# A change to a kernel

A Trainium2 kernel in raw Bass. Each change is traced through the code before it is run; then its result is given, and at the end why.

## The inputs

From the reference program:

~~~python
D_MODEL = 1024
BATCH = 1
SEQ = 2048
DEPTH = 1
DEC_BATCH = 8
DEC_SEQ = 4
PAST_LEN = 2048
PAGE_SIZE = 128
CHUNK = 128
A_GROUPS = 4
A_WIDTH = D_MODEL // 2
A_GROUP_DIM = A_WIDTH // A_GROUPS
HEAD_DIM = 64
B_HEADS = (D_MODEL // 2) // HEAD_DIM
B_KV_HEADS = 2
B_GROUP = B_HEADS // B_KV_HEADS
WINDOW = 128
ROPE_THETA = 10000.0
N_BRANCH = 2
N_GROUPS = 4
EXPERTS_PER_GROUP = 8
N_EXPERTS = N_GROUPS * EXPERTS_PER_GROUP
TOP_K = 2
EXPERT_HIDDEN = D_MODEL // 4
MOE_BLOCK = 128
EPS = 1e-6
Q_WIDTH = B_HEADS * HEAD_DIM
KV_WIDTH = B_KV_HEADS * HEAD_DIM
PROJ_SPLITS = [A_WIDTH, 2 * A_WIDTH, 2 * A_WIDTH + Q_WIDTH, 2 * A_WIDTH + Q_WIDTH + KV_WIDTH, 2 * A_WIDTH + Q_WIDTH + 2 * KV_WIDTH]
PROJ_COLS = 2 * A_WIDTH + Q_WIDTH + 2 * KV_WIDTH + N_BRANCH * D_MODEL
kernel_name = "gated_parallel_chunkmlp_swa_hmoe_step"
_drawn_inputs = setup_inputs
def setup_inputs(seed: int = 0) -> dict:
    key = jax.random.key(seed)
    ks = jax.random.split(key, 32)
    f32 = jnp.float32
    def nrm(k, shape, scale=1.0):
        return jax.random.normal(k, shape, f32) * scale
    L = DEPTH
    D = D_MODEL
    cw = min(WINDOW, PAST_LEN)
    return {
        'x_prompt': nrm(ks[0], (BATCH, SEQ, D)),
        'x_sample': nrm(ks[1], (DEC_BATCH, DEC_SEQ, D)),
        'cache_k': nrm(ks[2], (L, DEC_BATCH, cw, B_KV_HEADS, HEAD_DIM)),
        'cache_v': nrm(ks[3], (L, DEC_BATCH, cw, B_KV_HEADS, HEAD_DIM)),
        'c_prompt': nrm(ks[4], (BATCH, D)),
        'c_sample': nrm(ks[5], (DEC_BATCH, D)),
        'w_ada': nrm(ks[6], (L, D, 6 * D), 0.5 * D ** -0.5),
        'b_ada': nrm(ks[7], (L, 6 * D), 0.02),
        'norm1_g': 1.0 + nrm(ks[8], (L, D), 0.02),
        'w_in': nrm(ks[9], (L, D, PROJ_COLS), D ** -0.5),
        'ln_v_g': 1.0 + nrm(ks[10], (L, A_WIDTH), 0.02),
        'ln_v_b': nrm(ks[11], (L, A_WIDTH), 0.02),
        'w_s': nrm(ks[12], (L, A_GROUPS, CHUNK, CHUNK), CHUNK ** -0.5),
        'b_s': 1.0 + nrm(ks[13], (L, A_GROUPS, CHUNK), 0.02),
        'attn_sinks': nrm(ks[14], (L, B_HEADS), 0.5),
        'w_pa': nrm(ks[15], (L, A_WIDTH, D), A_WIDTH ** -0.5),
        'w_pb': nrm(ks[16], (L, Q_WIDTH, D), Q_WIDTH ** -0.5),
        'w_o': nrm(ks[17], (L, D, D), D ** -0.5),
        'norm2_g': 1.0 + nrm(ks[18], (L, D), 0.02),
        'w_rg': nrm(ks[19], (L, D, N_GROUPS), D ** -0.5),
        'b_rg': nrm(ks[20], (L, N_GROUPS), 0.01),
        'w_re': nrm(ks[21], (L, D, N_EXPERTS), D ** -0.5),
        'b_re': nrm(ks[22], (L, N_EXPERTS), 0.01),
        'w_gate': nrm(ks[23], (L, N_EXPERTS, D, EXPERT_HIDDEN), D ** -0.5),
        'w_up': nrm(ks[24], (L, N_EXPERTS, D, EXPERT_HIDDEN), D ** -0.5),
        'w_down': nrm(ks[25], (L, N_EXPERTS, EXPERT_HIDDEN, D), EXPERT_HIDDEN ** -0.5),
        'normf_g': 1.0 + nrm(ks[26], (D,), 0.02),
    }
def setup_inputs(seed=0):
    import zlib
    import numpy as np
    out = dict(_drawn_inputs(seed))
    spreads = {}
    factors = {'cache_k': 2.884,
     'norm1_g': 2.69,
     'ln_v_g': 2.686,
     'ln_v_b': 2.755,
     'b_s': 8.0,
     'attn_sinks': 63.882,
     'norm2_g': 5.338,
     'b_rg': 8.0,
     'b_re': 8.0,
     'normf_g': 7.669}
    for name, (base, spread) in spreads.items():
        noise = np.random.default_rng([zlib.crc32(name.encode()), seed]).standard_normal(out[name].shape)
        drawn = base * np.exp(spread * noise) if base else spread * noise
        out[name] = __import__('jax').numpy.asarray(drawn.astype(out[name].dtype))
    for name, factor in factors.items():
        out[name] = (out[name] * factor).astype(out[name].dtype)
    return out
~~~

## The kernel

This version passes the check below. Parts that the changes do not touch are left out, as marked.

~~~python
from contextlib import ExitStack
import numpy as np
import concourse.bass as bass
from concourse import mybir
F32 = mybir.dt.float32
F32R = mybir.dt.float32r
I32 = mybir.dt.int32
U32 = mybir.dt.uint32
ALU = mybir.AluOpType
ACT = mybir.ActivationFunctionType
AX_X = mybir.AxisListType.X
P = 128
D = 1024
KD = D // P
SEQ = 2048
PAST = 2048
DEC_B, DEC_T = 8, 4
MS = DEC_B * DEC_T
NT = SEQ // P
# ... lines 20 to 22 left out
HD = 64
NH = 8
NKV = 2
NC = NH // NKV
# ... lines 27 to 32 left out
MIX_COLS = 2 * AW + NH * HD + 2 * NKV * HD
# ... lines 34 to 97 left out
            wa = [weights_a.enter_context(nc.sbuf_tensor(f"w_mix_{x}", [P, KD, MIX_COLS], F32R)) for x in ("hi", "lo")]
# ... lines 99 to 102 left out
def tools(nc, ctx):
    def sb(name, shape, dt=F32):
        return ctx.enter_context(nc.sbuf_tensor(name, shape, dt))
# ... lines 106 to 110 left out
    def sem(name):
        used.append(nc.alloc_semaphore(name))
        return used[-1]
# ... lines 114 to 119 left out
def condition(nc, a, s, kept, wa):
# ... lines 121 to 123 left out
    BUFS = 4
    with ExitStack() as ctx:
        sb, sem = tools(nc, ctx)
# ... lines 127 to 134 left out
        raw = sb("w_mix_raw", [P, 2, MIX_COLS])
        c_in, ident_in, b_in, raw_in0, raw_in1 = [sem(n) for n in ("c_in", "ident_in", "b_ada_in", "raw_in0", "raw_in1")]
        w_in, raw_in = [sem(f"w_ada_in{n}") for n in range(BUFS)], (raw_in0, raw_in1)
# ... lines 138 to 142 left out
        def _(sp):
# ... lines 144 to 158 left out
        def _(pool):
            for k in range(KD):
                if k >= 2:
                    pool.wait_ge(lo_ready, k - 1)
                pool.dma_start(raw[:, k % 2, :], a["w_in"][0, k * P:(k + 1) * P, 0:MIX_COLS]).then_inc(raw_in[k % 2], 16)
        @block.scalar
        def _(act):
            act.wait_ge(c_in, 32)
            nc.scalar.activation(c_tanh[:, :], c_rows[:, :], ACT.Tanh, scale=0.5).then_inc(tanhed, 1)
            for k in range(KD):
                act.wait_ge(raw_in[k % 2], 16 * (k // 2 + 1))
                nc.scalar.copy(wa[0][:, k, :], raw[:, k % 2, :]).then_inc(hi_ready, 1)
        @block.vector
        def _(dve):
# ... lines 173 to 179 left out
            for n in range(NCH):
                dve.wait_ge(hi_ready, n + 1)
                nc.vector.tensor_tensor(wa[1][:, n, :], raw[:, n % 2, :], wa[0][:, n, :].bitcast(F32),
                                        ALU.subtract).then_inc(lo_ready, 1)
# ... lines 184 to 191 left out
        def _(pe):
# ... lines 193 to 207 left out
def three(pe, out, left, right, first=True, last=True):
# ... lines 209 to 212 left out
def sweep_mixers(nc, a, s, kept, wa, outs):
    k_prompt, v_prompt, k_sample, v_sample, chunk_v = outs[2:]
    with ExitStack() as ctx:
        sb, sem = tools(nc, ctx)
        ps = banks(nc, ctx, "mix")
        x = sb("x_rows", [P, D])
        hT = [sb(f"hT_{n}", [P, KD, P], F32R) for n in ("hi", "lo")]
# ... lines 220 to 287 left out
        def _(sp):
# ... lines 289 to 358 left out
            for t, src in ((ck, "cache_k"), (cv, "cache_v")):
                sp.dma_start(t, a[src][0].rearrange("b r g d -> r b (g d)")).then_inc(cache_in, 16)
# ... lines 361 to 389 left out
        def _(pool):
# ... lines 391 to 422 left out
        def _(act):
# ... lines 424 to 426 left out
            def high(i, m, first=False):
# ... lines 428 to 431 left out
                for n in range(2):
                    last = nc.scalar.copy(hT[0][:, 4 * n:4 * n + 4, 0:m],
                                          ps[n][:, :].rearrange("p (k m) -> p k m", m=P)[:, :, 0:m])
                last.then_inc(hi_ready, 1)
            def keep_k(i):
                act.wait_ge(scored, i + 1)
                nc.scalar.copy(kT[:, 0, :], kT[:, 1, :]).then_inc(k_moved, 1)
            def keep_v(i, first):
                if not first:
                    act.wait_ge(pv_done, i)
                nc.scalar.copy(vv[:, 0, :], vv[:, 1, :]).then_inc(v_moved, 1)
                act.wait_ge(v_moved, i * 2 + 1)
                nc.scalar.copy(vv[:, 1, :], vv[:, 2, :]).then_inc(v_moved, 1)
            def back_probs(i):
                act.wait_ge(p_turned, i + 1)
                for n in (6, 7):
                    last = nc.scalar.copy(pT[:, 4 * n - 16:4 * n - 12, :], ps[n][:, :].rearrange("p (k m) -> p k m", m=P))
                last.then_inc(pT_a, 1)
            def back_out(i):
# ... lines 451 to 453 left out
                nc.scalar.copy(obT[:, 0, :], ps[4][:, :]).then_inc(obT_hi, 1)
            def values(i, m, first):
# ... lines 456 to 458 left out
                nc.scalar.copy(vv[0:m, 2, :], ps[2][0:m, 128:256]).then_inc(vb_ready, 1)
# ... lines 460 to 462 left out
            def turned(i, m, first):
                act.wait_ge(qk_turned, i + 1)
                nc.scalar.copy(qT[:, :, 0:m], ps[0][:, :].rearrange("p (k m) -> p k m", m=P)[:, :, 0:m]).then_inc(qT_ready, 1)
                if not first:
                    act.wait_ge(k_moved, i)
                nc.scalar.copy(kT[:, 1, 0:m], ps[1][:, 0:m]).then_inc(kT_ready, 1)
# ... lines 469 to 473 left out
            def out_a(i, m, first):
# ... lines 475 to 477 left out
                view = lambda t: t.rearrange("p (k m) -> p k m", m=P)[:, :, 0:m]
                nc.scalar.copy(view(oaT[:, 0, :]), view(ps[2][:, :])).then_inc(oaT_hi, 1)
            def softmax(i):
                for h in range(NH):
                    act.wait_ge(maxed, i * 2 + 1 + h // 4)
                    last = nc.scalar.activation(sc[:, h, :], sc[:, h, :], ACT.Exp, scale=HD ** -0.5,
                                                bias=tiny[:, 16 + h:17 + h], accum_out=tiny[:, 32 + h:33 + h])
                last = nc.scalar.activation(tiny[:, 40:48], tiny[:, 24:32], ACT.Exp).then_inc(probs, 1)
            def tile(i, first=False, m_next=P):
                values(i, P, first)
                gelu_v(i, P)
                if not first:
                    back_probs(i - 1)
                turned(i, P, first)
                if first:
                    act.wait_ge(ws_turned, 1)
                    nc.scalar.copy(wsT[:, :, :], ps[6][:, :].rearrange("p (g i) -> p g i", i=P)).then_inc(wsT_ready, 1)
                    nc.scalar.copy(wsT_s[:, :, :], ps[7][0:MS, 0:4 * MS].rearrange("p (g i) -> p g i", i=MS)).then_inc(wsT_ready, 1)
                else:
                    back_out(i - 1)
                keep_v(i, first)
                gelu_u(i, P, first)
                high(i + 1, m_next)
                out_a(i, P, first)
                softmax(i)
                keep_k(i)
# ... lines 504 to 523 left out
            for j in range(2):
                nc.scalar.activation(s_rows[:, j, :], s_rows[:, j, :], ACT.Exp, scale=HD ** -0.5,
# ... lines 526 to 529 left out
            nc.scalar.copy(obT[:, 0, :].rearrange("p (k m) -> p k m", m=P)[:, :, 0:MS], obT_f).then_inc(obT_hi, 1)
        @block.vector
        def _(dve):
# ... lines 533 to 538 left out
            def low(i, m):
                dve.wait_ge(hi_ready, i + 1)
                for n in range(2):
                    last = nc.vector.tensor_tensor(hT[1][:, 4 * n:4 * n + 4, 0:m],
                                                   ps[n][:, :].rearrange("p (k m) -> p k m", m=P)[:, :, 0:m],
                                                   hT[0][:, 4 * n:4 * n + 4, 0:m].bitcast(F32), ALU.subtract)
                last.then_inc(lo_ready, 1)
            def rotary(i, m, src, heads, done):
                w = heads * HD
                r3 = lambda t: t[0:m, 0:w].rearrange("p (h d) -> p h d", d=HD)
                co = rope[0:m, 0:HD].unsqueeze(1).to_broadcast([m, heads, HD])
                si = rope[0:m, HD:HD + HALF].unsqueeze(1).to_broadcast([m, heads, HALF])
                so = rope[0:m, HD + HALF:2 * HD].unsqueeze(1).to_broadcast([m, heads, HALF])
                nc.vector.tensor_tensor(r3(t1), r3(src), co, ALU.mult)
                nc.vector.tensor_tensor(r3(t2)[:, :, 0:HALF], r3(src)[:, :, HALF:HD], si, ALU.mult)
                nc.vector.tensor_tensor(r3(t2)[:, :, HALF:HD], r3(src)[:, :, 0:HALF], so, ALU.mult).then_inc(done, 1)
                dve.wait_ge(done, i + 1)
# ... lines 556 to 569 left out
            def norm_v(i, m, c, between=None):
# ... lines 571 to 576 left out
                nc.vector.tensor_scalar(v[0:m, :], v[0:m, :], stats[0:m, 6:7], tiny[0:m, 4:5], ALU.subtract, ALU.mult).then_inc(d_front, 1)
# ... lines 578 to 592 left out
            def low_a(i, m):
                dve.wait_ge(oaT_hi, i + 1)
                view = lambda t: t.rearrange("p (k m) -> p k m", m=P)[:, :, 0:m]
                nc.vector.tensor_tensor(view(oaT[:, 1, :]), view(ps[2][:, :]), view(oaT[:, 0, :]).bitcast(F32),
                                        ALU.subtract).then_inc(oaT_lo, 1)
            def softmax(i, mask_i, half):
# ... lines 599 to 611 left out
                nc.vector.scalar_tensor_tensor(out=at(8), in0=at(8), scalar=HD ** -0.5, in1=sink[:, heads],
# ... lines 613 to 615 left out
                nc.vector.tensor_tensor(at(24), sink[:, heads], at(8), ALU.subtract).then_inc(maxed, 1)
# ... lines 617 to 633 left out
            def low_b(i):
                dve.wait_ge(obT_hi, i + 1)
                nc.vector.tensor_tensor(obT[:, 1, :], ps[4][:, :], obT[:, 0, :].bitcast(F32), ALU.subtract).then_inc(obT_lo, 1)
            def tile(i, mask_i, first=False, m_next=P, g_next=mod):
                c = queries(i, P)
                if not first:
                    sums(i - 1)
                keys(i, P, c)
                norm_v(i, P, c, None if first else lambda: back_probs(i - 1))
                norm(i + 1, m_next, g_next)
                if not first:
                    low_b(i - 1)
                out_a(i, P, bs)
                low(i + 1, m_next)
                softmax(i, mask_i, 0)
                low_a(i, P)
                softmax(i, mask_i, 1)
# ... lines 651 to 683 left out
            nc.vector.scalar_tensor_tensor(out=tiny[:, 8:10], in0=tiny[:, 8:10], scalar=HD ** -0.5, in1=sink_s[:, :],
# ... lines 685 to 699 left out
            for g in range(NKV):
                src = ps[6][0:HD, g * P:(g + 1) * P].rearrange("p (b c t) -> p c b t", b=DEC_B, c=NC)
                last = nc.vector.tensor_copy(obT_f[g * HD:(g + 1) * HD, :, :].rearrange("p c (b t) -> p c b t", t=DEC_T), src)
            last.then_inc(smp_out, 1)
            dve.wait_ge(obT_hi, S + 1)
            view = lambda t: t.rearrange("p (k m) -> p k m", m=P)[:, :, 0:MS]
            nc.vector.tensor_tensor(view(obT[:, 1, :]), obT_f, view(obT[:, 0, :]).bitcast(F32), ALU.subtract).then_inc(obT_lo, 1)
        @block.tensor
        def _(pe):
            ident = kept["ident"]
            def turn(out, src, m=P):
                return nc.tensor.transpose(out, src, ident[0:m, 0:m])
# ... lines 712 to 724 left out
            def tile(i, m, first=False):
# ... lines 726 to 756 left out
                if not first:
# ... lines 758 to 760 left out
                    for j in range(2):
                        for g in range(NKV):
                            heads = pT[:, 2 * NC * g:2 * NC * (g + 1), :].rearrange("p (h j) q -> p h j q", j=2)[:, :, j, :]
                            last = nc.tensor.matmul(ps[4][g * HD:(g + 1) * HD, :].rearrange("p (h q) -> p h q", h=NC),
                                                    vv[:, j, g * HD:(g + 1) * HD], heads, start=(j == 0), stop=(j == 1))
# ... lines 766 to 774 left out
            def scores(i, first):
# ... lines 776 to 779 left out
                for h in (0, 4, 1, 5, 2, 6, 3, 7):
                    g, c = h // NC, h % NC
                    last = nc.tensor.matmul(ps[4 + h // 2][:, (h % 2) * 2 * P:(h % 2 + 1) * 2 * P],
                                            qT[g * HD:(g + 1) * HD, c, :],
                                            kT[g * HD:(g + 1) * HD, :, :].rearrange("p j k -> p (j k)"), start=True, stop=True)
# ... lines 785 to 816 left out
            for b in range(DEC_B):
                for g in range(NKV):
                    at = slice(g * P + b * 16, g * P + (b + 1) * 16)
                    rows = slice(g * HD, (g + 1) * HD)
# ... lines 821 to 838 left out
            for b in range(DEC_B):
                for g in range(NKV):
                    at = slice(g * P + b * 16, g * P + (b + 1) * 16)
                    cols = slice(g * HD, (g + 1) * HD)
                    nc.tensor.matmul(ps[6][0:HD, at], cv[:, b, cols], pT_s[:, at], start=True, stop=False)
                    last = nc.tensor.matmul(ps[6][0:HD, at], v_new[:, b, cols], pT2_s[:, at], start=False, stop=True)
            last.then_inc(smp_scored, 1)
def view(t, m, n):
    return t.rearrange("p (k m) -> p k m", m=P)[:, 0:n, 0:m]
def sweep_gate_a(nc, a, s, kept):
    with ExitStack() as ctx:
# ... lines 850 to 856 stand in the diff
        ma = sb("ma_rows", [P, 2, D])
# ... lines 858 to 860 left out
        wc = [sb(f"w_ada_part{n}", [P, 4, 512]) for n in range(2)]
# ... lines 862 to 869 stand in the diff
        stored_ma, stored_pb = (sem("ga_st_ma0"), sem("ga_st_ma1")), (sem("ga_st_pb0"), sem("ga_st_pb1"))
        wc_in, c_ready, ada_done = (sem("ga_wc_in0"), sem("ga_wc_in1")), sem("ga_c_now"), sem("ga_ada")
# ... lines 872 to 874 left out
        def slices():
            for k in range(KD):
                yield a["w_in"][0, k * P:(k + 1) * P, GATE_A:GATE_A + D]
            for k in range(4):
                yield a["w_pa"][0, k * P:(k + 1) * P, :]
        @block.sync
        def _(sp):
            def load_h(i, par, m):
                src = s["hT"][bass.ds(i, 1), :, :].rearrange("o p c -> p (o c)")
                sp.dma_start(view(hb[:, par, :], m, 16).bitcast(F32), view(src, m, 16)).then_inc(tile_in[par], 16)
            def load_o(i, par, m):
                for n in range(2):
                    src = s["oT"][bass.ds(i, 1), n, :, :].rearrange("o p c -> p (o c)")
                    sp.dma_start(view(ob[:, par, n, :], m, 8).bitcast(F32), view(src, m, 8)).then_inc(tile_in[par], 16)
            def load(i, par, m, before):
                sp.wait_ge(pb_done, before)
                load_h(i, par, m)
                load_o(i, par, m)
            def load_ada(k, half, done=None):
                if done is not None:
# ... lines 895 to 916 stand in the diff
            scale2 = slice(32 * PARTS.index(SCALE2), 32 * PARTS.index(SCALE2) + R)
# ... lines 918 to 929 left out
        def _(pool):
            def store(i, par, m):
                pool.wait_ge(ma_ready, i + 1)
                pool.dma_start(s["ma"][bass.ds(i * P, m), :], ma[0:m, par, :]).then_inc(stored_ma[par], 16)
# ... lines 934 to 941 left out
                pool.wait_ge(stored_pb[par], 16 * (NT // 2 + 1 - par))
# ... lines 943 to 950 stand in the diff
                    act.wait_ge(ma_ready, i)
                for n in range(2):
                    last = nc.scalar.activation(tg[0:m, n * 512:(n + 1) * 512], ps[n][0:m, :], ACT.Tanh, scale=0.5)
                last.then_inc(tanhed, 1)
                act.wait_ge(pb_done, i + 1)
                if second is not None:
                    act.wait_ge(stored_pb[par], second)
                for n in range(2):
                    last = nc.scalar.copy(pb[0:m, par, n * 512:(n + 1) * 512], ps[4 + n][0:m, :])
                last.then_inc(pb_ready, 1)
# ... lines 961 to 966 left out
        @block.vector
# ... lines 968 to 975 stand in the diff
                nc.vector.tensor_copy(c_now[half][:, :], kept["c_t"][:, bass.ds(k, 1), :].rearrange("p o r -> p (o r)")).then_inc(c_ready, 1)
            def tile(i, par, m, second):
                dve.wait_ge(tanhed, i + 1)
                dve.wait_ge(pa_done, i + 1)
                if second is not None:
                    dve.wait_ge(stored_ma[par], second)
                for n in range(2):
                    at = slice(n * 512, (n + 1) * 512)
                    last = nc.vector.scalar_tensor_tensor(out=ma[0:m, par, at], in0=tg[0:m, at], scalar=1.0, in1=ps[2 + n][0:m, :],
                                                          op0=ALU.add, op1=ALU.mult)
                last.then_inc(ma_ready, 1)
# ... lines 987 to 1007 left out
        def _(pe):
            def product(bank, lhs, k0, nk, m, first):
                for k in range(nk):
                    if first:
                        pe.wait_ge(raw_lo, k0 + k + 1)
                    for n in range(2):
                        last = three(nc.tensor, ps[bank + n][0:m, :], (lhs(0, k), lhs(1, k)),
                                     (w[0][:, k0 + k, n * 512:(n + 1) * 512], w[1][:, k0 + k, n * 512:(n + 1) * 512]),
                                     k == 0, k == nk - 1)
                return last
            def tile(i, par, m, landed, first):
                pe.wait_ge(tile_in[par], landed if not first else 16)
                if not first:
                    pe.wait_ge(tanhed, i)
                product(0, lambda h, k: hb[:, par, (h * KD + k) * P:(h * KD + k) * P + m], 0, KD, m, first).then_inc(gated, 1)
                if first:
                    pe.wait_ge(tile_in[par], landed)
                else:
                    pe.wait_ge(ma_ready, i)
                product(2, lambda h, k: ob[:, par, 0, (h * 4 + k) * P:(h * 4 + k) * P + m], KD, 4, m, first).then_inc(pa_done, 1)
                if not first:
                    pe.wait_ge(pb_ready, i)
                product(4, lambda h, k: ob[:, par, 1, (h * 4 + k) * P:(h * 4 + k) * P + m], KD + 4, 4, m, first).then_inc(pb_done, 1)
            def condition(i, half, landed, first=False, last=False):
                pe.wait_ge(wc_in[half], landed)
                pe.wait_ge(c_ready, i + 1)
                for j in range(4):
                    done = nc.tensor.matmul(ps[6 + half][32 * j:32 * j + R, :], c_now[half][:, :], wc[half][:, j, :],
                                            start=first, stop=last, tile_position=(0, 32 * j))
                done.then_inc(ada_done, 1)
            tile(0, 0, P, 48, True)
            condition(0, 0, 16, first=True)
            tile(1, 1, P, 48, False)
            condition(1, 1, 16, first=True)
            with pe.Fori(1, NT // 2 - 1) as p:
                for par in range(2):
                    tile(p * 2 + par, par, P, p * 48 + 48, False)
                    condition(p * 2 + par, par, p * 16 + 16)
            for par in range(2):
                tile(NT - 2 + par, par, P, 48 * (NT // 2), False)
                condition(NT - 2 + par, par, 16 * (NT // 2), last=True)
            tile(NT, 0, MS, 48 * (NT // 2 + 1), False)
def gate_b(nc, a, s, kept, sem, ps, small, ready, early):
# ... lines 1051 to 1057 stand in the diff
        ma = sb("ma_b", [P, D])
        pb = sb("pb_b", [P, D])
        mb = sb("merged", [P, D])
        mT = [sb(f"merged_T_{n}", [P, D], F32R) for n in ("hi", "lo")]
        mods = sb("mod_b", [P, 3, D])
# ... lines 1063 to 1069 stand in the diff
        rb = sb("b_router", [P, N_GROUPS + NE])
        before = sb("before", [P, P])
# ... lines 1072 to 1079 left out
        slots = sb("route_slots", [P, 2], U32)
        rec = sb("slot_record", [P, 2, 3], I32)
# ... lines 1082 to 1088 stand in the diff
        m_turned, mT_hi, mT_lo = sem("gb_m_turned"), sem("gb_mT_hi"), sem("gb_mT_lo")
        x1_step, x1_ready, x1_sumsq, root = sem("gb_x1_step"), sem("gb_x1"), sem("gb_sumsq"), sem("gb_root")
# ... lines 1091 to 1094 left out
        k_step = sem("gb_rank_step")
        filled = sem("gb_filled")
# ... lines 1097 to 1106 stand in the diff
                src = s["hT"][bass.ds(i, 1), :, :].rearrange("o p c -> p (o c)")
                sp.dma_start(view(hb[:, :], m, 16).bitcast(F32), view(src, m, 16)).then_inc(h_in, 16)
            def load_m(i, m, first=False):
                if not first:
                    sp.wait_ge(merged, i)
                sp.dma_start(ma[0:m, :], s["ma"][bass.ds(i * P, m), :]).then_inc(m_in, 16)
                sp.dma_start(pb[0:m, :], s["pb"][bass.ds(i * P, m), :]).then_inc(m_in, 16)
            def load_x(i, m, first=False):
# ... lines 1115 to 1117 left out
                src = a["x_prompt"][0, bass.ds(i * P, P), :] if m == P else a["x_sample"].rearrange("b t d -> (b t) d")
                sp.dma_start(x[0:m, :], src).then_inc(x_in, 16)
            def stores(i, m):
                sp.wait_ge(x1_ready, i + 1)
# ... lines 1122 to 1130 stand in the diff
                cols = slice(part * D, (part + 1) * D)
                sp.dma_start(mods[:, n, :], s["ada"][0:1, cols].to_broadcast([P, D])).then_inc(const_in, 16)
                sp.dma_start(mods_s[:, n, :], s["ada"][1:1 + DEC_B, cols].unsqueeze(1).to_broadcast([DEC_B, DEC_T, D])).then_inc(const_in, 16)
            sp.dma_start(wr[:, :, 0:N_GROUPS], a["w_rg"][0].rearrange("(k p) c -> p k c", p=P)).then_inc(const_in, 16)
            sp.dma_start(wr[:, :, N_GROUPS:], a["w_re"][0].rearrange("(k p) c -> p k c", p=P)).then_inc(const_in, 16)
            sp.dma_start(rb[:, 0:N_GROUPS], a["b_rg"][0:1, :].to_broadcast([P, N_GROUPS])).then_inc(const_in, 16)
# ... lines 1137 to 1145 stand in the diff
                load_m(i + 2, P)
                stores(i, P)
                load_x(i + 1, P)
            load_h(NT, MS)
# ... lines 1150 to 1156 left out
        def on_gpsimd(pool):
# ... lines 1158 to 1182 left out
            rms(NT, MS)
            scatter(NT - 1, P)
# ... lines 1185 to 1192 stand in the diff
                    act.wait_ge(merged, i)
                for n in range(2):
                    last = nc.scalar.activation(tg[0:m, n * 512:(n + 1) * 512], ps[n][0:m, :], ACT.Tanh, scale=0.5)
                last.then_inc(tanhed, 1)
            def split(i, m, first=False):
# ... lines 1198 to 1200 left out
                for n in range(2):
                    last = nc.scalar.copy(view(mT[0][:, n * 512:(n + 1) * 512], m, 4), view(ps[2 + n][:, :], m, 4))
                last.then_inc(mT_hi, 1)
            def square(i, m):
# ... lines 1205 to 1208 left out
                nc.scalar.activation(h2[0:m, :], x[0:m, :], ACT.Square, accum_out=tb[0:m, 0:1]).then_inc(x1_sumsq, 1)
            def h2_out(i, m):
# ... lines 1211 to 1213 left out
                for n in range(2):
                    last = nc.scalar.copy(view(h2T[:, n * 512:(n + 1) * 512], m, 4), view(ps[4 + n][:, :], m, 4))
# ... lines 1216 to 1221 left out
            gate(0, P, True)
            split(0, P, True)
            gate(1, P)
            act.wait_ge(filled, 32)
            def frame(i, m=P, m1=P, m2=P, first=False):
# ... lines 1227 to 1231 left out
                if m2:
                    gate(i + 2, m2)
# ... lines 1234 to 1239 left out
            frame(NT, m=MS, m1=0, m2=0)
            route(NT, MS)
# ... lines 1242 to 1249 stand in the diff
                nc.vector.tensor_scalar(mods[:, 0, :], mods[:, 0, :], 0.5, None, ALU.mult).then_inc(gate1_halved, 1)
                nc.vector.tensor_scalar(mods_s[:, 0, :], mods_s[:, 0, :], 0.5, None, ALU.mult).then_inc(gate1_halved, 1)
                nc.vector.tensor_copy(idf[:, :], small[:, 40:41]).then_inc(gate1_halved, 1)
                dve.wait_ge(gate1_halved, 3)
            def gate(i, m, first=False):
# ... lines 1255 to 1261 left out
                nc.vector.tensor_tensor(mb[0:m, :], tg[0:m, :], ma[0:m, :], ALU.add).then_inc(merged, 1)
            def split(i, m):
                dve.wait_ge(mT_hi, i + 1)
                for n in range(2):
                    at = slice(n * 512, (n + 1) * 512)
                    last = nc.vector.tensor_tensor(view(mT[1][:, at], m, 4), view(ps[2 + n][:, :], m, 4), view(mT[0][:, at], m, 4).bitcast(F32), ALU.subtract)
                last.then_inc(mT_lo, 1)
            def residual(i, m, g):
                dve.wait_ge(o_done, i + 1)
                dve.wait_ge(x_in, i * 16 + 16)
                for n in range(2):
                    at = slice(n * 512, (n + 1) * 512)
                    last = nc.vector.tensor_tensor(xo[0:m, at], ps[6 + n][0:m, :], g[0:m, 0, at], ALU.mult)
                last.then_inc(x1_step, 1)
                dve.wait_ge(x1_step, i + 1)
                nc.vector.tensor_tensor(x[0:m, :], x[0:m, :], xo[0:m, :], ALU.add).then_inc(x1_ready, 1)
            def norm(i, m, g):
                dve.wait_ge(root, i + 1)
                nc.vector.scalar_tensor_tensor(out=h2[0:m, :], in0=x[0:m, :], scalar=tb[0:m, 2:3], in1=g[0:m, 1, :],
                                               op0=ALU.mult, op1=ALU.mult).then_inc(h2_step, 1)
                dve.wait_ge(h2_step, i + 1)
                nc.vector.tensor_tensor(h2[0:m, :], h2[0:m, :], g[0:m, 2, :], ALU.add).then_inc(h2_ready, 1)
            def route(i, m):
# ... lines 1285 to 1296 left out
                nc.vector.tensor_scalar(r[0:m, 40:44], lg, gm, None, ALU.subtract).then_inc(g_diff, 1)
# ... lines 1298 to 1306 left out
                nc.vector.tensor_tensor(r[0:m, 49:50], r[0:m, 105:106], r[0:m, 104:105], ALU.subtract).then_inc(v_diff, 1)
# ... lines 1308 to 1345 left out
            gate(0, P, True)
            split(0, P)
            gate(1, P)
            constants_ready()
            residual(0, P, mods)
            def frame(i, m=P, m1=P, m2=P, first=False):
# ... lines 1352 to 1356 left out
                if m2:
                    gate(i + 2, m2)
# ... lines 1359 to 1370 left out
        def on_tensor(pe):
            ident = kept["ident"]
            def product(bank, lhs, k0, m, first=False):
                for k in range(KD):
                    if first:
                        pe.wait_ge(raw_lo, k0 + k + 1)
# ... lines 1377 to 1381 left out
            def gate(i, m, first=False):
# ... lines 1383 to 1385 left out
                product(0, lambda h, k: hb[:, (h * KD + k) * P:(h * KD + k) * P + m], 0, m, first).then_inc(gated, 1)
            def turn(i, m, src, bank, done):
                for k in range(KD):
                    last = nc.tensor.transpose(ps[bank + k // 4][:, (k % 4) * P:(k % 4) * P + m], src[0:m, k * P:(k + 1) * P], ident[0:m, 0:m])
                last.then_inc(done, 1)
            def turn_m(i, m):
# ... lines 1392 to 1394 left out
                turn(i, m, mb, 2, m_turned)
# ... lines 1396 to 1401 left out
            def turn_h2(i, m):
# ... lines 1403 to 1405 left out
                turn(i, m, h2, 4, h2_turned)
# ... lines 1407 to 1418 left out
            gate(0, P, True)
            turn_m(0, P)
            gate(1, P)
            out(0, P, True)
            turn_m(1, P)
            def frame(i, m=P, m1=P, m2=P, first=False):
                if m2:
                    gate(i + 2, m2)
# ... lines 1427 to 1446 left out
def load_gate_up(sp, a, ring, e, slot, done):
    ww = ring[:, slot * GU:(slot + 1) * GU].rearrange("p (k c) -> p k c", k=KD)
    one = lambda t: t[0, bass.ds(e, 1), :, :].rearrange("o (k p) h -> p (o k) h", p=P)
    sp.dma_start(ww[:, :, 0:EH], one(a["w_gate"])).then_inc(done, 16)
    sp.dma_start(ww[:, :, EH:], one(a["w_up"])).then_inc(done, 16)
def load_down(sp, a, ring, e, slot, done):
    ww = ring[:, slot * DOWN:(slot + 1) * DOWN].rearrange("p (k c) -> p k c", k=2)
    sp.dma_start(ww, a["w_down"][0, bass.ds(e, 1), :, :].rearrange("o (k p) d -> p (o k) d", p=P)).then_inc(done, 16)
def list_blocks(nc, kept, sb, sem, ps, small, ready):
# ... lines 1456 to 1465 left out
    def on_vector(dve):
# ... lines 1467 to 1486 left out
        step(nc.vector.tensor_tensor(f[:, 3:4], number, f[:, 1:2], ALU.subtract))
# ... lines 1488 to 1490 left out
        step(nc.vector.tensor_scalar(rest[:, :], ends_i[0:1, NE - 1:NE], 1, None, ALU.subtract))
# ... lines 1492 to 1505 left out
def experts(nc, a, s, kept, sb, sem, ps, ring, downs, listing, ready, outs):
# ... lines 1507 to 1509 left out
    xT = [[sb(f"gathered_T{n}_{part}", [P, KD, P], F32R) for part in ("hi", "lo")] for n in range(2)]
# ... lines 1511 to 1522 left out
    w_hi, w_lo = sem("e_w_hi"), sem("e_w_lo")
# ... lines 1524 to 1530 left out
    sumsq, mean, root, done = sem("c_sumsq"), sem("c_mean"), sem("c_root"), sem("c_done")
    xc, (gate, gate_s, gf) = late_rows(ring)
# ... lines 1533 to 1535 left out
    def pairs(sp, i, m):
        src = s["y2"][i * 2 * P:i * 2 * P + 2 * m, :].rearrange("(t k) d -> t k d", k=2)
        sp.dma_start(pair[i % NB][0:m], src).then_inc(g_in[i % NB], 16)
# ... lines 1539 to 1555 left out
    def on_sync(sp):
# ... lines 1557 to 1578 left out
        def expert(g, slot, first=False):
# ... lines 1580 to 1583 left out
            wait_apart(sp, w_lo, last_block(n - RING) * 2, passed)
# ... lines 1585 to 1599 left out
        for n, e in ((0, NE - 4), (1, NE - 2)):
            wait_apart(sp, w_lo, last_block(e) * 2, passed)
# ... lines 1602 to 1604 left out
            if n == 0:
                wait_apart(sp, w_lo, last_block(NE - 3) * 2, passed)
# ... lines 1607 to 1615 left out
        for par in range(2):
# ... lines 1617 to 1628 left out
    def on_gpsimd(pool):
# ... lines 1630 to 1632 left out
        def gather(b, slot, landed, first=False):
            if not first:
                wait_apart(pool, x_turned, b - 1, passed)
            wait_apart(pool, idx_in[slot], landed, passed)
            pool.indirect_dma_start(out=xg[:, slot % 2, :], out_offset=None, in_=s["h2"],
# ... lines 1638 to 1644 left out
        def step(b, slot, landed):
            gather(b + 2, (slot + 2) % 4, landed)
# ... lines 1647 to 1673 left out
    def on_scalar(act):
# ... lines 1675 to 1680 left out
        def turned(b, slot):
# ... lines 1682 to 1685 left out
            for n in range(2):
                last = nc.scalar.copy(xT[par][0][:, 4 * n:4 * n + 4, :], ps[n][:, :].rearrange("p (k m) -> p k m", m=P))
            last.then_inc(xT_hi, 1)
            tokens(b + 4, slot)
        def weights(b, par, parts=(0, 1)):
# ... lines 1691 to 1696 left out
            for n in parts:
                nc.scalar.copy(wg[par][0][:, n * HG:(n + 1) * HG], ring[:, bass.ds(slot * GU + n * HG, HG)]).then_inc(w_hi, 1)
# ... lines 1699 to 1704 left out
        def weigh(b, slot, landed, before):
# ... lines 1706 to 1708 left out
            act.wait_ge(rec_in[slot], landed)
# ... lines 1710 to 1714 left out
        for n in range(2):
            nc.scalar.copy(wg[0][0][:, n * HG:(n + 1) * HG], ring[:, n * HG:(n + 1) * HG]).then_inc(w_hi, 1)
# ... lines 1717 to 1728 left out
        def step(b, slot, landed, before):
# ... lines 1730 to 1734 left out
            weigh(b - 1, (slot - 1) % 4, landed, before)
# ... lines 1736 to 1756 left out
        def store(i, m):
            dst = outs[0][0, i * P:(i + 1) * P, :] if i < NT else outs[1].rearrange("b t d -> (b t) d")
            act.wait_ge(done, i + 1)
# ... lines 1760 to 1770 left out
    def on_vector(dve):
        def turned(b, par):
            dve.wait_ge(xT_hi, b + 1)
            for n in range(2):
                last = nc.vector.tensor_tensor(xT[par][1][:, 4 * n:4 * n + 4, :], ps[n][:, :].rearrange("p (k m) -> p k m", m=P),
                                               xT[par][0][:, 4 * n:4 * n + 4, :].bitcast(F32), ALU.subtract)
            last.then_inc(xT_lo, 1)
        def weights(b, par):
            slot = listed(dve, 0, b)
            for n in range(2):
                at = slice(n * HG, (n + 1) * HG)
                dve.wait_ge(w_hi, b * 2 + 1 + n)
                nc.vector.tensor_tensor(wg[par][1][:, at], ring[:, bass.ds(slot * GU + n * HG, HG)], wg[par][0][:, at].bitcast(F32),
                                        ALU.subtract).then_inc(w_lo, 1)
# ... lines 1785 to 1794 left out
        for n in range(2):
            at = slice(n * HG, (n + 1) * HG)
            dve.wait_ge(w_hi, 1 + n)
            nc.vector.tensor_tensor(wg[0][1][:, at], ring[:, at], wg[0][0][:, at].bitcast(F32), ALU.subtract).then_inc(w_lo, 1)
# ... lines 1799 to 1820 left out
        def norm(i, m):
            dve.wait_ge(root, i + 1)
            nc.vector.scalar_tensor_tensor(out=xc(i, m), in0=xc(i, m), scalar=t[0:m, i % NB, 2:3], in1=gf[0:m, :],
                                           op0=ALU.mult, op1=ALU.mult).then_inc(done, 1)
# ... lines 1825 to 1831 left out
    def on_tensor(pe):
# ... lines 1833 to 1841 left out
        def gate_up(b, par):
            pe.wait_ge(w_lo, b * 2 + 2)
# ... lines 1844 to 1886 left out
        def tile(i, m):
            k = i % NB
            pe.wait_ge(g_in[k], i // NB * 16 + 16)
            if i == 0:
                wait_apart(pe, xT_lo, rest * 2 + 3, passed)
            elif i == 1:
                wait_apart(pe, h_ready, rest * 2 + 2, passed)
            elif i == 2:
                wait_apart(pe, y_out, rest * 2 + 2, passed)
            if i >= NB:
                pe.wait_ge(weighted, i - NB + 1)
            for h in range(2):
                for n in range(2):
                    last = nc.tensor.matmul(ps[2 * k + h][0:m, :], ident[0:m, 0:m], pair[k][0:m, n, h * 512:(h + 1) * 512],
                                            start=(n == 0), stop=(n == 1))
            last.then_inc(paired, 1)
# ... lines 1903 to 1905 left out
def finish(nc, a, s, kept, outs):
    with ExitStack() as ctx:
        sb, sem = tools(nc, ctx)
# ... lines 1909 to 1927 left out
        def _(sp):
# ... lines 1929 to 1931 left out
        def _(pool):
# ... lines 1933 to 1935 left out
        def _(act):
# ... lines 1937 to 1939 left out
        def _(dve):
# ... lines 1941 to 1944 left out
        def _(pe):
# ... lines 1946 to 1961 left out
        a[n.split("_", 1)[1]] = nc.dram_tensor(n, v.shape, mybir.dt.from_np(v.dtype), kind="ExternalInput").ap()
# ... lines 1963 to 1966 left out
~~~

## The check

Each version is built for the chip and then run in the instruction-level simulator with its race detector on. The run must end, and the outputs must be finite and agree with the reference within bounds. A version can fail by a data race, a semaphore race, a deadlock, NaN or inf, wrong values, a read of memory that it has not written, or a refusal by the build. The simulator fills memory that was never written with NaN and refuses most reads of bytes that still belong to an earlier tile.

## Change 1, to the kernel above

~~~diff
--- before.py
+++ after.py
@@ -850,7 +850,10 @@
         sb, sem = tools(nc, ctx)
         ps = banks(nc, ctx, "ga")
         KW = KD + 8
-        w = [sb(f"w_a_{n}", [P, KW, D], F32R) for n in ("hi", "lo")]
+        with nc.sbuf_tensor("w_a_raw", [P, KW, D], F32) as w_raw:
+            pass
+        w_lo, w_hi = [sb(f"w_a_{n}", [P, KW, D], F32R) for n in ("lo", "hi")]
+        w = (w_hi, w_lo)
         hb = sb("h_parts", [P, 2, 2 * D], F32R)
         ob = sb("mixer_parts", [P, 2, 2, 2 * AW], F32R)
         tg = sb("tanh_rows", [P, D])
@@ -862,8 +865,8 @@
         c_now = [sb(f"c_now{n}", [P, R]) for n in range(2)]
         sums = sb("ada_late", [P, D])
         gain = sb("norm2_late", [P, D])
-        raw = (wc[1][:, 0:2, :].rearrange("p a c -> p (a c)"), wc[1][:, 2:4, :].rearrange("p a c -> p (a c)"), ma[:, 0, :], ma[:, 1, :])
-        raw_in, raw_hi, raw_lo = [sem(f"ga_raw_in{n}") for n in range(4)], sem("ga_raw_hi"), sem("ga_raw_lo")
+        raw = lambda k: w_raw[:, k, :]
+        raw_in, raw_hi, raw_lo = [sem(f"ga_raw_in{n}") for n in range(8)], sem("ga_raw_hi"), sem("ga_raw_lo")
         tile_in = (sem("ga_tile_in0"), sem("ga_tile_in1"))
         gated, pa_done, pb_done = sem("ga_gate"), sem("ga_pa"), sem("ga_pb")
         tanhed, ma_ready, pb_ready = sem("ga_tanh"), sem("ga_ma"), sem("ga_pb_rows")
@@ -895,22 +898,23 @@
                     sp.wait_ge(ada_done, done)
                 src = a["w_ada"][0, bass.ds(k * P, P), PARTS[0] * D:].rearrange("p (a c) -> p a c", a=4)
                 sp.dma_start(wc[half][:, :, :], src[:, :, half * 512:(half + 1) * 512]).then_inc(wc_in[half], 16)
-            load_h(0, 0, P)
             for k, src in enumerate(slices()):
-                if k >= 4:
-                    sp.wait_ge(raw_lo, k - 3)
-                sp.dma_start(raw[k % 4], src).then_inc(raw_in[k % 4], 16)
+                if k >= 8:
+                    sp.wait_ge(raw_hi, k - 7)
+                sp.dma_start(raw(k), src).then_inc(raw_in[k % 8], 16)
+                if k == 0:
+                    load_h(0, 0, P)
                 if k == KD:
                     load_o(0, 0, P)
             for c in range(NC):
-                sp.wait_ge(raw_lo, KD + 4 + c - 3)
+                k = KD + 4 + c
+                sp.wait_ge(raw_hi, k - 7)
                 for g in range(NKV):
                     h = g * NC + c
-                    sp.dma_start(raw[c][g * HD:(g + 1) * HD], a["w_pb"][0, h * HD:(h + 1) * HD, :]).then_inc(raw_in[c], 16)
+                    sp.dma_start(raw(k)[g * HD:(g + 1) * HD], a["w_pb"][0, h * HD:(h + 1) * HD, :]).then_inc(raw_in[k % 8], 16)
+            load_h(1, 1, P)
             load_ada(0, 0)
-            load_h(1, 1, P)
             load_o(1, 1, P)
-            sp.wait_ge(raw_lo, KW)
             load_ada(0, 1)
             for j, part in enumerate(PARTS):
                 sp.dma_start(sums[32 * j:32 * j + R, :], a["b_ada"][0:1, part * D:(part + 1) * D].to_broadcast([R, D])).then_inc(bias_in, 16)
@@ -943,8 +947,8 @@
         @block.scalar
         def _(act):
             for k in range(KW):
-                act.wait_ge(raw_in[k % 4], 16 * (k // 4 + 1) + (16 if k >= KD + 4 else 0))
-                nc.scalar.copy(w[0][:, k, :], raw[k % 4]).then_inc(raw_hi, 1)
+                act.wait_ge(raw_in[k % 8], 16 * (k // 8 + 1) + (16 if k >= KD + 4 else 0))
+                nc.scalar.copy(w[0][:, k, :], raw(k)).then_inc(raw_hi, 1)
             def tile(i, par, m, first, second):
                 act.wait_ge(gated, i + 1)
                 if not first:
@@ -968,8 +972,7 @@
         def _(dve):
             for k in range(KW):
                 dve.wait_ge(raw_hi, k + 1)
-                nc.vector.tensor_tensor(w[1][:, k, :], raw[k % 4], w[0][:, k, :].bitcast(F32), ALU.subtract).then_inc(raw_lo, 1)
-            dve.wait_ge(raw_lo, KW)
+                nc.vector.tensor_tensor(w[1][:, k, :], raw(k), w[0][:, k, :].bitcast(F32), ALU.subtract).then_inc(raw_lo, 1)
             def condition(i, k, half, before):
                 if before is not None:
                     wait_apart(dve, ada_done, before, passed)
@@ -1051,7 +1054,12 @@
     with ExitStack() as ctx:
         sb = lambda name, shape, dt=F32: ctx.enter_context(nc.sbuf_tensor(name, shape, dt))
         KW = 2 * KD
-        halves = [[sb(f"w_b_{m}_{n}", [P, KD, D], F32R) for n in ("hi", "lo")] for m in ("gate", "out")]
+        halves, raws = [], []
+        for m in ("gate", "out"):
+            with nc.sbuf_tensor(f"w_b_{m}_raw", [P, KD, D], F32) as w_raw:
+                raws.append(w_raw)
+            w_lo, w_hi = [sb(f"w_b_{m}_{n}", [P, KD, D], F32R) for n in ("lo", "hi")]
+            halves.append((w_hi, w_lo))
         w = lambda part, k: halves[k // KD][part][:, k % KD, :]
         hb = sb("h_parts_b", [P, 2 * D], F32R)
         tg = sb("tanh_b", [P, D])
@@ -1063,7 +1071,7 @@
         x = sb("x_b", [P, D])
         h2 = sb("h2_b", [P, D])
         xo = sb("attn_out", [P, D])
-        raw = (x, xo, mb, h2)
+        raw = lambda k: raws[k // KD][:, k % KD, :]
         h2T = sb("h2_T", [P, D])
         mods_s = sb("mod_b_sample", [MS, 3, D])
         wr = sb("w_router", [P, KD, N_GROUPS + NE])
@@ -1082,7 +1090,7 @@
         idf = sb("token_ids_f", [P, 1])
         o_done, scattered, counted = ready["o_done"], ready["scattered"], ready["counted"]
         stored_x1, stored_h2 = ready["stored_x1"], ready["stored_h2"]
-        raw_in, raw_hi, raw_lo = [sem(f"gb_raw_in{n}") for n in range(4)], sem("gb_raw_hi"), sem("gb_raw_lo")
+        raw_in, raw_hi, raw_lo = [sem(f"gb_raw_in{n}") for n in range(8)], sem("gb_raw_hi"), sem("gb_raw_lo")
         const_in, setup = sem("gb_const"), sem("gb_setup")
         h_in, m_in, x_in = sem("gb_h_in"), sem("gb_m_in"), sem("gb_x_in")
         gated, tanhed, merged = sem("gb_gate"), sem("gb_tanh"), sem("gb_merged")
@@ -1097,10 +1105,10 @@
         passed = sem("gb_waits_passed")
         def on_sync(sp):
             def weights(k):
-                if k >= 4:
-                    sp.wait_ge(raw_lo, k - 3)
+                if k >= 8:
+                    sp.wait_ge(raw_hi, k - 7)
                 src = a["w_in"][0, k * P:(k + 1) * P, GATE_B:GATE_B + D] if k < KD else a["w_o"][0, (k - KD) * P:(k - KD + 1) * P, :]
-                sp.dma_start(raw[k % 4][:, :], src).then_inc(raw_in[k % 4], 16)
+                sp.dma_start(raw(k), src).then_inc(raw_in[k % 8], 16)
             def load_h(i, m, first=False):
                 if not first:
                     sp.wait_ge(gated, i)
@@ -1122,9 +1130,10 @@
                 sp.dma_start(s["x1"][bass.ds(i * P, m), :], x[0:m, :]).then_inc(stored_x1, 16)
                 sp.wait_ge(h2_ready, i + 1)
                 sp.dma_start(s["h2"][bass.ds(i * P, m), :], h2[0:m, :]).then_inc(stored_h2, 16)
-            load_h(0, P, True)
             for k in range(KW):
                 weights(k)
+                if k == 0:
+                    load_h(0, P, True)
                 if k == KD:
                     load_m(0, P, True)
             for n, part in enumerate((GATE1, SCALE2, SHIFT2)):
@@ -1137,9 +1146,8 @@
             sp.dma_start(rb[:, N_GROUPS:], a["b_re"][0:1, :].to_broadcast([P, NE])).then_inc(const_in, 16)
             sp.dma_start(small[:, :], a["small"]).then_inc(const_in, 16)
             sp.dma_start(before[:, :], a["before"]).then_inc(const_in, 16)
-            sp.wait_ge(raw_lo, KW)
+            load_h(1, P)
             load_x(0, P, True)
-            load_h(1, P)
             load_m(1, P)
             with sp.Fori(0, NT - 2) as i:
                 load_h(i + 2, P)
@@ -1185,8 +1193,8 @@
             scatter(NT, MS)
         def on_scalar(act):
             for k in range(KW):
-                act.wait_ge(raw_in[k % 4], 16 * (k // 4 + 1))
-                nc.scalar.copy(w(0, k), raw[k % 4][:, :]).then_inc(raw_hi, 1)
+                act.wait_ge(raw_in[k % 8], 16 * (k // 8 + 1))
+                nc.scalar.copy(w(0, k), raw(k)).then_inc(raw_hi, 1)
             def gate(i, m, first=False):
                 act.wait_ge(gated, i + 1)
                 if not first:
@@ -1242,8 +1250,7 @@
         def on_vector(dve):
             for k in range(KW):
                 dve.wait_ge(raw_hi, k + 1)
-                nc.vector.tensor_tensor(w(1, k), raw[k % 4][:, :], w(0, k).bitcast(F32), ALU.subtract).then_inc(raw_lo, 1)
-            dve.wait_ge(raw_lo, KW)
+                nc.vector.tensor_tensor(w(1, k), raw(k), w(0, k).bitcast(F32), ALU.subtract).then_inc(raw_lo, 1)
             def constants_ready():
                 dve.wait_ge(const_in, 16 * 12)
                 dve.wait_ge(setup, 5)
~~~

### Trace

1. Hunks in order.
   - Gate A weights: `w_a_raw` [P,16,1024] F32 is opened and closed, then `w_lo` and `w_hi` are allocated, and `w = (w_hi, w_lo)`.
   - `raw` becomes a lambda over `w_raw` instead of four slots in `wc[1]` and `ma`; `raw_in` grows from 4 to 8 semaphores.
   - Gate A sync: the throttle is `raw_hi >= k-7` from k = 8, `load_h(0,0,P)` moves behind slice 0, `load_h(1,1,P)` moves before `load_ada(0,0)`, and the wait for `raw_lo` KW goes.
   - Gate A scalar and vector use `raw(k)` and `raw_in[k % 8]`, and the trailing vector wait goes.
   - Gate B: two raw tensors `w_b_gate_raw` and `w_b_out_raw`, each over its own lo/hi pair; `raw` leaves `x, xo, mb, h2`; 8 semaphores.
   - Gate B sync: the same throttle, `load_h(0)` behind weight 0, `load_h(1)` before `load_x(0)`, no `raw_lo` KW wait. Scalar and vector change as in gate A.

2. Where does `w_raw` lie once its `with` has ended? It takes 16*1024*4 = 65536 bytes per partition and is released before `w_lo` of the same size is requested. An allocator that reuses released space gives `w_lo` the same start, so `raw(k)` and `w_lo[:, k, :]` are the same 4096 bytes. In gate B each raw is 32768 bytes, and its lo half follows at once; `halves.append((w_hi, w_lo))` keeps part 0 as hi. The allocator itself is not printed. The kernel's `weights_a` stack suggests release before the kernel's end is in use. The footprint afterwards equals the old one, because lo and hi were both there before, so no space sum is needed.

3. What if `w_raw` overlapped `w_hi` instead? Then the scalar copy would destroy the source of the subtraction. The tuple `("lo", "hi")` allocates lo first, which puts the alias on lo. The reordering serves exactly this.

4. Gate A, one slice through the engines, k = 0. The DMA fills `raw(0)` and adds 16 to `raw_in[0]`. Scalar waits for 16*(0+1) = 16, copies to `w_hi[0]` and makes `raw_hi` 1. Vector waits `raw_hi >= 1` and writes `w[1][:, 0, :]` from `raw(0)` minus hi. The output and in0 are the same bytes at the same element positions. A two-input fp32 op has only 1x on the Vector engine (the Trainium skill, "VectorE: DVE Perf Modes", gives `tensor_tensor` no 2-port mode), so there is no second-port stream running ahead, and each element is read before its own result is written. Operands are SBUF, full 128 partitions, same start quadrant. Legal.

5. Can anything still want the raw bytes after the lo write? Scalar reads `raw(k)` before `raw_hi` reaches k+1, and vector writes only after that. No later DMA touches the slot, since every k has its own row. That makes `raw_hi` rather than `raw_lo` a sufficient throttle: it guards a semaphore, not a buffer.

6. Do the eight semaphores count right? k = 7: `raw_in[7]` waits 16. k = 8: sync waits `raw_hi >= 1`, hence scalar has passed its wait on `raw_in[0] >= 16`; the next wait is 16*2 = 32. k = 11: `raw_in[3]` waits 32 after `raw_hi >= 4`. k = 12: sync waits 5, two DMAs add 32 to a count of 16, giving 48, and scalar waits 16*2+16 = 48. k = 15: sync waits 8, `raw_in[7]` reaches 48, wait 48. Two generations never overlap on one semaphore.

7. The `w_pb` pieces: `raw(k)[g * HD:(g + 1) * HD]` slices a [128,1024] pattern on partitions 0:64 and 64:128, covering the row block entirely. No unwritten byte reaches scalar.

8. `tile_in[0]` needs care. PE's first tile waits 16 for `load_h(0,0)`, while `load_o(0,0)` adds 32 more to the same semaphore. Could those meet the wait first? Old order: `load_h` first, and `load_o` at k = 8 behind `raw_lo >= 5`. New order: slice 0, `load_h`, slices 1 to 7, a wait for `raw_hi >= 1`, slice 8, `load_o`. Slice 0 precedes `load_h`, so its completion no longer says anything about `load_h`. The Trainium skill page "DMA: Bandwidth & Descriptors" says two DMAs in flight on one semaphore can fill each other's counts. The protection left is ring order on each engine: each engine's `load_h` increment comes before its `load_o` increments, with seven 512 KiB loads between them. For 16 to be met wrongly, one engine would have to run ahead of another by all seven. Strictly, nothing forbids that on the chip. In the old code the PE wait was not ordered before `load_o` by any semaphore either, but the old throttle did put the completion of a later load on that queue ahead of `load_o`. The window is narrower in code and remains an open risk.

9. `tile_in[1]`: `load_h(1,1)` adds 16, `load_o(1,1)` adds 32, and PE waits 48. Only the full count is used, so moving `load_h(1,1)` is harmless. `hb[:,1]` has no earlier reader in this sweep.

10. What did the removed gate A waits protect? `load_ada(0,1)` writes `wc[1]`, formerly raw slots 0 and 1; nothing else printed touches `wc[1]` before it. Vector's tile writes `ma`, formerly slots 2 and 3; now nothing loads there. PE still waits `raw_lo` k0+k+1 through 16 in the first tile for all three products (k0 = 0, 8, 12), and later tiles follow in PE order. Both waits had only the old slots to guard.

11. Gate B, by hand: k = 0 and 8 use `raw_in[0]` with 16 and 32; k = 15 uses `raw_in[7]` with 32, behind `raw_hi >= 8`. `raws[k // KD][:, k % KD, :]` picks gate for 0 to 7 and out for 8 to 15, matching `halves[k // KD]`. PE's product waits on `raw_lo` when `first`.

12. Does the moved `load_h(1, P)` create a cycle? It waits `gated >= 1`. PE's gate(0) needs `h_in` 16, issued after weight 0, and `raw_lo` 1 to 8. All sixteen weights, `load_m(0)` and the constants were issued before. PE does not need `x` for gate(0). Sync then proceeds to `load_x(0)` and `load_m(1)`, which waits `merged >= 1`; merged(0) needs `m_in` from `load_m(0)`. No cycle. `h_in` carries only `load_h`, and the second is issued after PE passed the first.

13. `x`, `xo`, `mb` and `h2` lose a full initial write. Are any read unwritten? `x` is filled by `load_x`, `xo[0:m]` by residual before the add, `mb[0:m]` by the merge before `turn`, and `h2` by the Square or norm before its readers. Tile 0 has m = 128; the last has m = 32 and reads 0:m. `ma` and `wc[1]` are likewise written before reads. No NaN enters there.

14. Readers on other engines: pool code in gate B is mostly left out. Nothing printed there waits on `raw_lo`. Whether the builder objects to a handle used after its scope is likewise unseen; the PE consumes only `w_hi` and `w_lo`, both written with F32R outputs by scalar and vector.

15. Weighing: the riskiest new access is the in-place `w[1]` subtraction over aliased raw bytes, closed by `dve.wait_ge(raw_hi, k + 1)` and row-private slots. The remaining doubts are the partial count on `tile_in[0]`, and the placement of the released tensor. Neither gives a certain fault, and the counts agree everywhere. The forecast is a pass, with a semaphore race on `tile_in[0]` as the likeliest alternative.

Verdict before the run: it passes the check (chance of passing: 77 in 100).

### Result

The version failed with a semaphore race.

~~~text
SemaphoreRace: PE (I-2216) waits for semaphore $110 ga_tile_in0 >= 16, which can be met by SP (I-1876) (incremented it to 16) and also by SP (I-1887) (incremented it to 48): on hardware the wait may pass after either.
~~~

## Trying a fix

Step 8 found this fault: SP I-1876 is `load_h(0, 0, P)`, reaching 16; I-1887 belongs to `load_o(0, 0, P)`, reaching 48; PE's wait is `tile_in[0]` in the first tile. A repair must order `load_o` after all sixteen counted increments, which an SP wait supplies.

~~~diff
--- before.py
+++ after.py
@@ -906,4 +906,5 @@
                     load_h(0, 0, P)
                 if k == KD:
+                    sp.wait_ge(tile_in[0], 16)
                     load_o(0, 0, P)
             for c in range(NC):
~~~

SP now issues `load_o(0, 0, P)` only after the full 16 from `load_h(0, 0, P)`, so its increments follow those that PE's wait counts. `load_h` is issued after slice 0 and needs nothing later, hence no deadlock; the totals 16 and 48 stay. `tile_in[1]` is waited on only at 48, and gate B's `h_in` and `m_in` loads are separated by `gated` and `merged`. The remaining risk is a hidden fault in left-out code or in the aliased raw tensors. Chance of passing: 87 in 100.

The patched version passed the check.

The run confirms that `sp.wait_ge(tile_in[0], 16)` clears the race and hides no second fault that this check finds; the patched version was not run on a chip. It cures the fault, but SP holds `load_o` and slices 9 to 15 until `load_h` lands. "A repair must order" is too strong: a separate semaphore would also do. "`tile_in[1]` is waited on only at 48" is false: its later waits rise to 384.

## Why change 1 failed

The rule comes from the message and from the Trainium skill page "DMA: Bandwidth & Descriptors": two DMAs in flight on one semaphore can fill each other's count. Fifteen engines' increments plus an early one make 16 while one engine's share of `hb` is missing, so a chip could multiply stale rows.

Before the change, slice 0 followed `load_h`, so the `raw_lo` waits before `load_o` likely covered it. That rests on the page's strongly ordered increments.

The trace in hindsight. Step 8 found the right semaphore and the lost order, then talked it down: "The window is narrower in code and remains an open risk." The window is wider: the old throttle closed it, as the step's preceding sentence indicates. The step weighed the distance between loads as protection, though queue position without an observed completion orders nothing across engines. It also counted seven loads between; slices 1 to 8 are eight, since slice 8 is issued before `load_o`.

Asking which DMA `raw_hi >= 1` proves complete would have settled it: slice 0, issued before the moved `load_h(0, 0, P)`. Step 15 then wrote "Neither gives a certain fault", although a wait that two unordered increments can meet is itself the listed failure. The in-place subtraction it ranked riskiest was not what failed, and it passed unchanged in the patched version.

To carry over. When a DMA is moved past another on its queue, and a wait takes a partial count of a semaphore shared with a later DMA, check which observed completion proved the first increment before the later one was issued, and whether it still does. If none does, the count is still safe when the later increment is ordered after the wait itself.
